# A change to a kernel

A Trainium2 kernel in Tile. Each change is traced through the code before it is run; then its result is given, and at the end why.

## The inputs

From the reference program:

~~~python
D_MODEL = 1024
BATCH = 1
SEQ = 1024
DEPTH = 2
DEC_BATCH = 8
DEC_SEQ = 16
PAST_LEN = 128
CHUNK = 64
N_A_LAYERS = DEPTH // 2
N_B_LAYERS = DEPTH - N_A_LAYERS
HG_EXPAND = 128
HG_HEADS = D_MODEL // HG_EXPAND
HG_K = HG_EXPAND
HG_V = D_MODEL // HG_HEADS
DA_HEADS = 8
DA_HEAD_DIM = D_MODEL // (2 * DA_HEADS)
DA_V_DIM = 2 * DA_HEAD_DIM
D_FF = 4 * D_MODEL
Q_BLOCK = 128
NORM_EPS = 1e-6
LAMBDA_STD = 0.1
kernel_name = 'yoco_hgrn2_diffattn_stream_step'
_drawn_inputs = setup_inputs
def setup_inputs(seed: int = 0) -> dict:
    key = jax.random.key(seed)
    ks = jax.random.split(key, 20)
    f32 = jnp.float32
    def w(k, shape, fan_in):
        return jax.random.normal(k, shape, f32) * (fan_in ** -0.5)
    def gain(k, shape):
        return 1.0 + 0.01 * jax.random.normal(k, shape, f32)
    return {
        'x_prompt': jax.random.normal(ks[0], (BATCH, SEQ, D_MODEL), f32),
        'x_sample': jax.random.normal(ks[1], (DEC_BATCH, DEC_SEQ, D_MODEL), f32),
        'cache_k': jax.random.normal(ks[2], (DEC_BATCH, PAST_LEN, DA_HEADS, 2, DA_HEAD_DIM), f32),
        'cache_v': jax.random.normal(ks[3], (DEC_BATCH, PAST_LEN, DA_HEADS, DA_V_DIM), f32),
        'state_hgrn': 0.5 * jax.random.normal(ks[4], (N_A_LAYERS, DEC_BATCH, HG_HEADS, HG_K, HG_V), f32),
        'norm_g': gain(ks[5], (DEPTH, 4, D_MODEL)),
        'w_hgrn_in': w(ks[6], (N_A_LAYERS, D_MODEL, 4 * D_MODEL), D_MODEL),
        'hgrn_lb_logits': 0.1 * jax.random.normal(ks[7], (N_A_LAYERS + 1, D_MODEL), f32),
        'hgrn_onorm_g': gain(ks[8], (N_A_LAYERS, D_MODEL)),
        'w_hgrn_out': w(ks[9], (N_A_LAYERS, D_MODEL, D_MODEL), D_MODEL),
        'kv_norm_g': gain(ks[10], (D_MODEL,)),
        'w_kv': w(ks[11], (D_MODEL, 2 * D_MODEL), D_MODEL),
        'w_dq': w(ks[12], (N_B_LAYERS, D_MODEL, D_MODEL), D_MODEL),
        'diff_lambda': LAMBDA_STD * jax.random.normal(ks[13], (N_B_LAYERS, 4, DA_HEAD_DIM), f32),
        'diff_subln_g': gain(ks[14], (N_B_LAYERS, DA_V_DIM)),
        'w_do': w(ks[15], (N_B_LAYERS, D_MODEL, D_MODEL), D_MODEL),
        'w_up': w(ks[16], (DEPTH, D_MODEL, D_FF), D_MODEL),
        'w_down': w(ks[17], (DEPTH, D_FF, D_MODEL), D_FF),
    }
def setup_inputs(seed=0):
    import zlib
    import numpy as np
    out = dict(_drawn_inputs(seed))
    spreads = {}
    factors = {'norm_g': 2.814,
     'hgrn_onorm_g': 7.478,
     'kv_norm_g': 5.824,
     'diff_lambda': 6.44,
     'diff_subln_g': 8.0}
    for name, (base, spread) in spreads.items():
        noise = np.random.default_rng([zlib.crc32(name.encode()), seed]).standard_normal(out[name].shape)
        drawn = base * np.exp(spread * noise) if base else spread * noise
        out[name] = __import__('jax').numpy.asarray(drawn.astype(out[name].dtype))
    for name, factor in factors.items():
        out[name] = (out[name] * factor).astype(out[name].dtype)
    return out
~~~

## The kernel

This version passes the check below. Parts that the changes do not touch are left out, as marked.

~~~python
import math
from contextlib import ExitStack
import concourse.bass as bass
import concourse.tile as tile
from concourse import mybir
from concourse.masks import make_identity
from concourse._compat import with_exitstack
F32 = mybir.dt.float32
F32R = mybir.dt.float32r
U8 = mybir.dt.uint8
BF16 = mybir.dt.bfloat16
AF = mybir.ActivationFunctionType
ALU = mybir.AluOpType
AX = mybir.AxisListType
PSUM = bass.MemoryType.PSUM
DRAM = bass.MemoryType.DRAM
P = 128
D = 1024
KT = D // P
NB = 9
NBP = 8
T = NB * P
TG = 384
NTG = T // TG
H = 8
# ... lines 26 to 28 left out
NP = NBP // 2
HT = NP * P
OPS = ("A11", "A12", "A22", "S1", "S2", "S3", "S4")
EPS = 1e-6
LEVELS = (1, 2, 4, 8, 16, 32, 64)
PIECES = ((0, 2, 1, 0, 1, 0), (1, 2, 1, 0, 2, 64), (2, 4, 2, 0, 2, 128), (4, 8, 4, 0, 4, 192),
          (8, 16, 8, 4, 8, 256), (8, 16, 8, 0, 4, 320), (16, 32, 16, 0, 16, 384))
BLOCKS = ((32, 512), (64, 576))
# ... lines 37 to 43 stand in the diff
FILL = (2, 0, 4, 0, 14)
AHEAD = 1
FIRST = (0, 1, 2, 3, 8, 4, 5, 6, 7)
# ... lines 47 to 52 left out
def view(ap, off, dims):
    return bass.AP(ap.tensor, ap.offset + off, [list(ap.ap[0])] + [list(d) for d in dims])
@with_exitstack
def tile_kernel(ctx, tc, x_prompt, x_sample, cache_k, cache_v, state_hgrn, norm_g, w_hgrn_in,
# ... lines 57 to 70 left out
    class Area:
        def __init__(self, stack, name, order="", **kw):
            self.stack, self.name, self.kw, self.pools, self.turns = stack, name, kw, {}, {}
            for tag in order.split():
                tag, _, n = tag.partition(":")
                if n:
                    self.turns[tag] = [0, int(n)]
                for i in range(int(n or 1)):
                    self.pool(tag + f"_{i}" * bool(n))
        def pool(self, tag):
            if tag not in self.pools:
                self.pools[tag] = self.stack.enter_context(
                    tc.tile_pool(name=f"{self.name}_{tag}", bufs=2, reuse_waits="tile", **self.kw))
            return self.pools[tag]
        def tile(self, shape, dtype, name, tag=None, **kw):
            tag = tag or name
            if tag in self.turns:
                i, n = self.turns[tag]
                self.turns[tag][0] = (i + 1) % n
                tag, kw = f"{tag}_{i}", dict(bufs=1)
            return self.pool(tag).tile(shape, dtype, tag=tag, name=name, **kw)
    cst = ctx.enter_context(tc.tile_pool(name="cst", bufs=1))
    glob = ctx.enter_context(tc.tile_pool(name="glob", bufs=1))
    dram = ctx.enter_context(tc.tile_pool(name="dram", bufs=1, space=DRAM))
# ... lines 95 to 101 stand in the diff
    def ps_aux(name):
        return ps[0].tile([P, 512], F32, tag="aux", name=name)
    def ps_wide(name):
        return ps[0].tile([P, 1024], F32, tag="wide", name=name)
    o_dr = [dram.tile([T, D], F32, tag=f"o{i}", name=f"o_dr{i}") for i in range(2)]
    h_dr = [dram.tile([T, D], F32, tag=f"h{i}", name=f"h_dr{i}") for i in range(3)]
    u_dr = [[dram.tile([NFP, P, HT], F32, tag=f"u{l}{c}", name=f"u_dr{l}{c}") for c in range(7)] for l in range(2)]
    us_dr = [[dram.tile([NFP, P, P], F32, tag=f"us{l}{c}", name=f"us_dr{l}{c}") for c in range(2)] for l in range(2)]
    t_dr = [[dram.tile([NFP, P, 512], F32, tag=f"td{l}{c}", name=f"t_dr{l}{c}") for c in range(2)] for l in range(2)]
    aTh = glob.tile([P, NB, KT, P], F32R, name="aTh")
    aTl = glob.tile([P, NB, KT, P], F32R, name="aTl")
    edge = ctx.enter_context(tc.tile_pool(name="edge", bufs=1, side="right"))
    edge.tile([P, 24], F32, name="edge")
    rings = [ExitStack()]
    wr = [Area(rings[0], "wr", "wst:2 whi:6 wlo:6", side="right")]
    def next_rings():
        rings[0].close()
        rings[0] = ExitStack()
        wr[0] = Area(rings[0], "wr", "wst:2 whi:6 wlo:6", side="right")
    pre = ctx.enter_context(ExitStack())
    prp = Area(pre, "pre", "mf raw tv mx e01 es  g0 jk ss rs_v rs_y rs_t "
               + " ".join(f"xb{b}" for b in reversed(range(NB))), side="right")
# ... lines 124 to 129 left out
    G_Q, G_KV, G_ON, G_SUB = 0, 8, 16, 24
    def load_w(src, a, n, gains=None, pool=None, sfx="", eng=None):
        pool = pool or wr[0]
        st = wr[0].tile([P, a, n], F32, tag="wst", name="wst", bufs=2)
# ... lines 134 to 139 left out
        lo = pool.tile([P, a, n], F32R, tag="wlo" + sfx, name="wlo", bufs=NW if not sfx else 1)
# ... lines 141 to 153 left out
        (eng or nc.vector).tensor_tensor(out=lo, in0=st, in1=hi.bitcast(F32), op=ALU.subtract)
        return hi, lo
    NW, NWO = 6, 5
    rsx = {}
    def rstd_of(ss, n, inv_d, pool, y=None):
        w = pool.tile([P, n], F32, tag="rs_v", name="rs_v", bufs=3)
        if y is None:
            y = pool.tile([P, n], F32, tag="rs_y", name="rs_y", bufs=3)
        t = pool.tile([P, n], F32, tag="rs_t", name="rs_t", bufs=3)
# ... lines 163 to 172 left out
    def sumsq(src, junk, pool):
        ss = pool.tile([P, 1], F32, tag="ss", name="ss", bufs=3)
        nc.scalar.activation(junk, src, AF.Square, accum_out=ss)
        return ss
    def bcast_gain(src, pool, bufs):
        g = pool.tile([P, D], F32, tag="gb", name="gb", bufs=bufs)
# ... lines 179 to 191 left out
    def half_T(src, hi, lo, tr=None, bank=None):
        tr = tr or (lambda o, i: nc.tensor.transpose(o, i, ident))
        pt = (bank or ps_aux)("pt").rearrange("p (k t) -> p k t", k=4)
        for k in range(4):
            tr(pt[:, k, :], src[:, k * P:(k + 1) * P])
        nc.scalar.copy(hi, pt)
        nc.vector.tensor_tensor(out=lo, in0=pt, in1=hi.bitcast(F32), op=ALU.subtract)
    def to_aT(a, b, psum=None, gain=None):
        for half in range(2):
# ... lines 201 to 215 left out
    def pre_norm(h, g2, junk, dst, pool, b):
        ss = sumsq(h, junk, pool)
# ... lines 218 to 240 left out
    def stats(blocks):
        ss = prp.tile([P, len(blocks)], F32, name="ss", bufs=4)
        for i, b in enumerate(blocks):
            jk = prp.tile([P, D], BF16, name="jk", bufs=1)
            nc.scalar.activation(jk, xb[b], AF.Square, accum_out=ss[:, i:i + 1])
        rs = rstd_of(ss, len(blocks), 1.0 / D, prp)
        for i, b in enumerate(blocks):
            rsx[b] = rs[:, i:i + 1]
    def norm_x(b):
        nc.vector.scalar_tensor_tensor(out=xb[b], in0=xb[b], scalar=rsx[b], in1=g0, op0=ALU.mult, op1=ALU.mult)
        to_aT(xb[b], b)
# ... lines 252 to 256 left out
    W0 = []
    g0 = prp.tile([P, D], F32, name="g0", bufs=1)
    for x in START.split():
        if x[0] == "x":
            load_x(int(x[1]))
        elif x[0] == "g":
# ... lines 263 to 268 stand in the diff
        elif x[0] == "r":
            r = 0
            for src in (hgrn_lb_logits[0:1], hgrn_lb_logits[1:2], norm_g[1:2, 0], kv_norm_g[None, :],
                        hgrn_onorm_g[0:1]):
                nc.sync.dma_start(out=raw[r:r + 8, :], in_=src.rearrange("o (a p) -> (o a) p", p=P))
                r += 8
            nc.sync.dma_start(out=raw[r:r + 1, :], in_=diff_subln_g)
        elif x[0] == "s":
# ... lines 277 to 280 left out
    for base, cm, st in ((0, 1, -16), (15, -1, 16)):
# ... lines 282 to 286 left out
    ssd = cst.tile([P, NBP, H], F32, name="ssd")
    rsd = cst.tile([P, NBP, H], F32, name="rsd")
# ... lines 289 to 292 left out
    gv = cst.tile([P, 33], F32, name="gv")
    mf = prp.tile([P, len(PIECES), 64], F32, name="mf", bufs=1)
    nc.gpsimd.memset(mf, 1.0)
    for li, (o, per, m, lo, hi, _) in enumerate(PIECES):
        v = mf[:, li, :].rearrange("p (j i) -> p j i", i=m)
        for base, cm, st in ((-lo, 1, -per), (hi - 1, -1, per)):
# ... lines 299 to 320 left out
    with ExitStack() as hs:
# ... lines 322 to 331 left out
        for h in range(H):
# ... lines 333 to 337 left out
            S = None
            for tg in range(NTG):
# ... lines 340 to 346 left out
                pf = ps_mm("pf")
# ... lines 348 to 361 left out
                V = hp.tile([P, 3, P], F32, name="V")
# ... lines 363 to 374 left out
                X = hp.tile([P, 3, 192], F32, name="X")
# ... lines 376 to 412 left out
                for c in range(3):
                    b = tg * 3 + c
                    cs = slice(c * P, (c + 1) * P)
                    smp = b == NBP
# ... lines 417 to 448 left out
                    else:
                        kt = hp.tile([P, P], F32, name="kt")
# ... lines 451 to 465 left out
                    if not smp:
# ... lines 467 to 475 left out
                        S = Sn
                        if b == NBP - 1:
                            nc.sync.dma_start(out=st_prompt[0, 0, h], in_=S)
                    else:
                        vh = hp.tile([P, P], F32R, name="vh", bufs=1)
                        vl = hp.tile([P, P], F32, tag="kt", name="vl")
                        nc.scalar.copy(vh, V[:, c, :])
                        nc.vector.tensor_tensor(out=vl, in0=V[:, c, :], in1=vh.bitcast(F32), op=ALU.subtract)
                        W1 = hp.tile([P, 2, 4, P], F32R, name="W1", bufs=1)
                        W2 = hp.tile([P, 4, P], F32R, name="W2", bufs=1)
# ... lines 486 to 497 left out
                        for q in range(2):
                            qr = slice(4 * q, 4 * q + 4)
                            own = slice(64 * q, 64 * q + 64)
                            nc.tensor.matmul(pw[:, qr, :], kst[:, q, :], W1[:, q], start=True, stop=False)
                            nc.tensor.matmul(pw[:, qr, :], kst[own, q, :], W2[own], start=False, stop=True)
                        nc.vector.tensor_tensor(out=Ss, in0=Ss, in1=pw, op=ALU.add)
                        nc.sync.dma_start(out=sto[h], in_=Ss)
    def out_weights(w, js, gains, pp):
        wv = w.rearrange("(k p) n -> p k n", p=P)
        W = {}
        for j in js:
            kr, nh = j % 4, j // 4
            W[kr, nh] = load_w(wv[:, 2 * kr:2 * kr + 2, nh * 512:(nh + 1) * 512], 2, 512, gains=gains and gains(kr),
                               eng=nc.gpsimd if gains is None else None, pool=pp if j >= NWO else None,
                               sfx=f"x{j}" if j >= NWO else "")
        return W
    def prepare(ob, b, o_src, osc, gain, pp, ts):
        nc.sync.dma_start(out=ob, in_=o_src[b * P:(b + 1) * P, :])
        rs = osc(ob, b, pp, ts)
        ov = ob.rearrange("p (h v) -> p h v", h=8)
        nc.vector.tensor_tensor(out=ov, in0=ov, in1=view(rs[:], 0, [(1, 8), (0, P)]), op=ALU.mult)
        to_aT(ob, b, ps_mm, gain)
    def out_half(o, W, nh, b):
        for k in range(KT):
            wt = W[k // 2, nh]
# ... lines 523 to 536 stand in the diff
                    prepare(block(b), b, o_src, osc, gain, pp, ts)
            order = LATE if early else range(NB)
            todo = [b for b in order if b not in early]
# ... lines 540 to 542 left out
            g1 = bcast_gain(g_post, pp, 2)
            g2 = bcast_gain(g_pre, pp, 2)
            done = set()
            for b in order:
                pm = ps_wide("pm")
                halves = [early[b]] if early.get(b) is not None else []
# ... lines 549 to 553 left out
                t = block(b) if b in early else blk[b]
                if early.get(b) is not None:
                    ss = ts.tile([P, 2], F32, name="ss", bufs=3)
                    for nh in range(2):
                        nc.scalar.activation(t[:, nh * 512:(nh + 1) * 512], halves[nh], AF.Square,
                                             accum_out=ss[:, nh:nh + 1])
                    nc.vector.tensor_tensor(out=ss[:, 0:1], in0=ss[:, 0:1], in1=ss[:, 1:2], op=ALU.add)
                    rs = rstd_of(ss[:, 0:1], 1, 1.0 / D, ts)
# ... lines 562 to 565 left out
                else:
                    rs = rstd_of(sumsq(pm, t, ts), 1, 1.0 / D, ts)
                    nc.vector.scalar_tensor_tensor(out=t, in0=pm, scalar=rs, in1=g1, op0=ALU.mult, op1=ALU.mult)
                hb = pp.tile([P, D], F32, tag="hb", name="hb", bufs=2)
                nc.sync.dma_start(out=hb, in_=h_old(b))
# ... lines 571 to 582 stand in the diff
        a11, a12, a21, a22 = e[:, 0:512], e[:, 512:D], o[:, 0:512], o[:, 512:D]
        tt = eng.tensor_tensor
        tt(out=a22, in0=a21, in1=a22, op=ALU.add)
        tt(out=a21, in0=a11, in1=a21, op=ALU.subtract)
        tt(out=a11, in0=a22, in1=a11, op=ALU.subtract)
        tt(out=a12, in0=a12, in1=a11, op=ALU.subtract)
        half_T(a11, aTh[:, j + NP, 0:4], aTl[:, j + NP, 0:4])
    def again(*a, **k):
        matmul(*a, skip_group_check=True, **k)
# ... lines 592 to 604 stand in the diff
                    return aTh[:, o:o + NP, k0 + k, :], aTl[:, o:o + NP, k0 + k, :]
                return SA[name][0][:, k, :], SA[name][1][:, k, :]
            def s_ops(name, src):
                n = name[1]
                SA[name] = h, lo = (R.tile([P, 4, HT], F32R, name=f"a{n}h", bufs=1),
# ... lines 610 to 616 stand in the diff
                for r, c in parts:
                    nc.scalar.copy(h[:, r, c], st[:, r, c])
                    nc.vector.tensor_tensor(out=lo[:, r, c], in0=st[:, r, c], in1=h[:, r, c].bitcast(F32),
                                            op=ALU.subtract)
                return h, lo
            r0, r1, c0, c1, ca = slice(0, 4), slice(4, 8), slice(0, P), slice(P, 2 * P), slice(0, 2 * P)
            def load(i):
# ... lines 624 to 632 stand in the diff
                tt(out=b21, in0=b21, in1=b22, op=ALU.subtract)
            W = {"P1": ("A11", 0, 0, 0), "P2": ("A12", 0, 1, 0), "P3": ("S4", 0, 1, 1), "P4": ("A22", 1, 1, 0),
                 "P5": ("S1", 1, 0, 0), "P6": ("S2", 1, 1, 1), "P7": ("S3", 1, 0, 1)}
            def prod(out, name, sets, start):
                a, s, r, c = W[name]
                wh, wl = sets[s]
                cs = slice(c * P, (c + 1) * P)
                for k in range(4):
                    mm3(out, (wh[:, 4 * r + k, cs], wl[:, 4 * r + k, cs]), a_op(a, k), start and k == 0,
                        k == 3, matmul if start else again)
            add = nc.vector.tensor_tensor
            def relu2(c):
                nc.scalar.activation(c, c, AF.Relu)
# ... lines 646 to 648 left out
            def cell(tag="c"):
                if tag == "c0" or not L:
                    return R.tile([P, HT], F32, name="c0", bufs=1)
                return L[0].tile([P, HT], F32, name="c", bufs=7)
            def h_sums(i, c11, c12, c21, c22):
                s1, s2, s4 = cell(), cell(), cell("c0")
                add(out=s1, in0=c21, in1=c22, op=ALU.add)
                add(out=s2, in0=s1, in1=c11, op=ALU.subtract)
                add(out=c21, in0=c11, in1=c21, op=ALU.subtract)
                add(out=s4, in0=c12, in1=s2, op=ALU.subtract)
                for n, c in (("S1", s1), ("S2", s2), ("S3", c21), ("S4", s4)):
# ... lines 660 to 671 stand in the diff
                        prod(X, op, sets, True)
                        p1 = R.tile([P, HT], F32, name="p1", bufs=1)
                        nc.scalar.copy(p1, X)
# ... lines 675 to 693 stand in the diff
                        Y = bank("Y")
                        prod(Y, op, sets, True)
                        u2 = R.tile([P, HT], F32, name="u2", bufs=1)
                        add(out=u2, in0=Y, in1=p1, op=ALU.add)
                        if pend is not None:
                            h_sums(i - 1, **pend)
                    elif op == "P5":
                        Z = bank("Z")
# ... lines 702 to 716 stand in the diff
                        for k in range(KT):
                            mm3(U[:, 0:2 * P], aT_blk(k, NBP), (wh[:, k, :], wl[:, k, :]), k == 0, k == KT - 1, matmul)
                        hs = R.tile([P, 2 * P], F32, name="hs", bufs=1)
                        nc.scalar.activation(hs, U[:, 0:2 * P], AF.Relu)
                        nc.gpsimd.tensor_tensor(out=hs, in0=hs, in1=hs, op=ALU.mult)
                    elif op == "P3":
                        prod(Z, op, sets, False)
                        c = C["c12"] = cell()
                        add(out=c, in0=Z, in1=u2, op=ALU.add)
                        relu2(c)
                        store(c, "A12", i)
                        pt = U[:, 2 * P:4 * P]
                        for s in range(2):
                            transpose(pt[:, s * P:(s + 1) * P], hs[:, s * P:(s + 1) * P])
# ... lines 731 to 734 left out
                        if nx is not None:
                            tset = split(nx, 2 * i + 3, [(r1, ca), (r0, ca)])
                    elif op == "P4":
                        prod(Y, op, sets, False)
                        c = C["c21"] = cell()
                        add(out=c, in0=Y, in1=p1, op=ALU.add)
# ... lines 741 to 743 left out
    PASSES = (("P1", "A11", "B11", 0), ("P2", "A12", "B21", 1), ("P5", "S1", "T1", 0), ("P3", "S4", "B22", 1),
              ("P6", "S2", "T2", None), ("P7", "S3", "T3", None), ("P4", "A22", "T4", None))
    SUMS = {"T1": ("B11", "B12"), "T2": ("B22", "T1"), "T3": ("B22", "B12"), "T4": ("B21", "T2")}
    late, left = [], []
    def to_operand(b, y, bank):
        for c in range(2):
            half_T(y[:, c] if len(y.shape) > 2 else y[:, c * 512:(c + 1) * 512],
                   aTh[:, b, 4 * c:4 * c + 4], aTl[:, b, 4 * c:4 * c + 4], transpose, bank)
    rest = ExitStack()
    def mlp_down(l, g_post, h_old, h_new, last):
        wd = w_down[l].rearrange("(i s p) n -> s p i n", s=2, p=P)
# ... lines 755 to 761 stand in the diff
            ysm = R.tile([P, 2, 512], F32, name="ysm", bufs=1)
            gp = nc.gpsimd.tensor_tensor
            vt = nc.vector.tensor_tensor
            def s_bank(name):
                return B.tile([P, 512], F32, name="S", bufs=2)
            def split(h, lo, st):
                nc.scalar.copy(h, st)
                vt(out=lo, in0=st, in1=h.bitcast(F32), op=ALU.subtract)
            H_ITEMS = [(p, c) for p in range(7) for c in range(NC // 2 if p == 6 else NC)]
            H_ITEMS += [(7, j) for j in range(NP)]
            hraw, Hop, Sop = {}, {}, {}
            def h_load(n):
# ... lines 774 to 776 left out
                hraw[n] = st = L.tile([P, 2, HT] if p < 7 else [P, NFP // 2, P], F32, tag="hst", name="hst", bufs=3)
# ... lines 778 to 793 left out
                    st = R.tile([P, 2, P], F32, name="sst", bufs=2)
# ... lines 795 to 806 left out
                st = R.tile([P, 2, 512], F32, name="wst" + x, bufs=3 if x == "a" else 2)
# ... lines 808 to 819 left out
            def w_split(m):
# ... lines 821 to 829 left out
                Wop[p, c, n] = [R.tile([P, 2, 512], F32R, name=f"w{z}", bufs=4) for z in "hl"]
                split(*Wop[p, c, n], st)
            gain, step = [], [0]
            def finish(b, y):
                if not gain:
                    g = R.tile([P, 2, 512], F32, name="gb", bufs=1)
                    nc.sync.dma_start(out=g.rearrange("p a n -> p (a n)"), in_=g_post.broadcast_to([P, D]))
                    gain.append(g)
                hb = R.tile([P, 2, 512], F32, name="hb", bufs=2)
# ... lines 839 to 846 stand in the diff
                if last:
                    return
                jk = R.tile([P, 2, 512], BF16, name="jk", bufs=1)
                ss = sumsq(hb, jk, R)
                rs = rstd_of(ss, 1, 1.0 / D, R)
                if b >= NBP - 2 and b < NBP:
                    left.append((b, hf, rs))
# ... lines 854 to 859 stand in the diff
                elif p == "P2":
                    nc.scalar.copy(aE[:, 0, j], o)
                elif p == "P5":
                    nc.scalar.copy(aO[:, 1, j], o)
                elif p == "P3":
                    nc.scalar.copy(aE[:, 1, j], o)
                elif p == "P6":
                    vt(out=aO[:, 0, j], in0=aO[:, 0, j], in1=o, op=ALU.add)
                    vt(out=aE[:, 1, j], in0=aE[:, 1, j], in1=aO[:, 0, j], op=ALU.add)
                    gp(out=aO[:, 1, j], in0=aO[:, 1, j], in1=aO[:, 0, j], op=ALU.add)
                elif p == "P7":
                    vt(out=aO[:, 1, j], in0=aO[:, 1, j], in1=o, op=ALU.add)
                elif p == "P4":
                    vt(out=aO[:, 0, j], in0=aO[:, 0, j], in1=o, op=ALU.add)
# ... lines 874 to 882 left out
            for pi, (p, an, bn, sh) in enumerate(PASSES):
                new = p in ("P1", "P5", "P6", "P7")
                if new:
                    O = [B.tile([P, 512], F32, name="D", bufs=6) for _ in range(NP)]
                if p in ("P1", "P5"):
                    smp = s_bank("S")
                mm = matmul if new else again
                tail = p == "P4"
                for c in range(NC // 2 if tail else NC):
                    (ah, al), (bh, bl) = Hop[pi, c], Wop[pi, c, bn]
                    for j in range(NP):
                        js = slice(j * P, (j + 1) * P)
                        for q in range(2):
                            mm3(O[j], (ah[:, q, js], al[:, q, js]), (bh[:, q], bl[:, q]), new and c == 0 and q == 0,
                                c == NC - 1 and q == 1, mm)
                        if c == NC - 1:
                            evac(p, j, O[j])
                    if sh is not None:
                        (sh_, sl_), (wh, wl) = Sop[pi, c], Wop[pi, c, "B12" if p == "P5" else bn]
                        for q in range(2):
                            mm3(smp, (sh_[:, q], sl_[:, q]), (wh[:, q], wl[:, q]), new and c == 0 and q == 0,
# ... lines 904 to 907 left out
                    for _ in range(2 if p == "P5" else 1):
                        w_load(nw + 5)
                        w_split(nw + 4)
                        nw += 1
# ... lines 912 to 917 stand in the diff
                    nc.scalar.copy(ysm[:, p == "P3"], smp)
                if p == "P6":
                    todo = [(b, aE[:, :, b]) for b in range(NP)]
                if p == "P3":
                    todo = [(NBP, ysm)]
                if tail:
                    for j in range(NP):
                        ah, al = Hop[7, j]
                        for q in range(NC):
                            bh, bl = Wop[pi, NC // 2 + q // 2, bn]
# ... lines 928 to 934 stand in the diff
        banks[0].close()
        mlp_up(l, blk, keep)
        mlp_down(l, g_post, h_old, h_new, last)
        if last:
            rest.close()
    def next_stage(place):
        for i, (b, hf, rs) in enumerate(left):
            nc.scalar.activation(place[:, i], hf, AF.Copy, scale=rs)
            late.append((b, place[:, i]))
        rest.close()
        next_rings()
# ... lines 946 to 952 stand in the diff
        if b < NBP:
            b0 = b // PAIR * PAIR
            if b0 not in scaled:
                scaled.add(b0)
                rstd_of(ssd[:, b0:b0 + PAIR, :].rearrange("p b h -> p (b h)"), 8 * PAIR, 1.0 / P, ts,
                        rsd[:, b0:b0 + PAIR, :].rearrange("p b h -> p (b h)"))
            return rsd[:, b, :]
        jk = pp.tile([P, D], F32, tag="hb", name="jk", bufs=2)
        nc.vector.tensor_tensor(out=jk, in0=ob, in1=ob, op=ALU.mult)
        ss = ts.tile([P, 8], F32, tag="ss8", name="ss8")
# ... lines 963 to 971 stand in the diff
        cvv = cache_v.rearrange("b s h d -> h s b d")
        dl = ap.tile([P, 4, 64], F32, name="dl", bufs=1)
        nc.sync.dma_start(out=dl, in_=diff_lambda.rearrange("o a d -> o (a d)").broadcast_to([P, 256]))
# ... lines 975 to 979 left out
        nc.vector.tensor_reduce(out=dsum, in_=dp, axis=AX.X, op=ALU.add)
# ... lines 981 to 985 left out
        nc.vector.tensor_tensor(out=view(fold[:], 0, [(32, 4), (1, 16)]),
                                in0=view(ident[:], 0, [(32, 4), (1, 16)]),
                                in1=view(ident[:], 16, [(32, 4), (1, 16)]), op=ALU.add)
        bm = ap.tile([P, 2, 8], F32, name="bm", bufs=1)
        nc.gpsimd.memset(bm, 1.0)
        for base, cm, st in ((0, 1, -32), (31, -1, 32)):
# ... lines 992 to 995 left out
        for base, cm, st in ((-16, 1, -32), (31, -1, 32)):
# ... lines 997 to 1000 left out
        nc.vector.tensor_reduce(out=cv, in_=c4, axis=AX.X, op=ALU.add)
        nc.vector.tensor_scalar(nl1, nlam, -1.0, None, op0=ALU.add)
        nc.vector.tensor_scalar(cv, cv, nl1, 1.0, op0=ALU.mult, op1=ALU.add)
        Qx = ap.tile([P, 8, 2, 16], F32, name="Qx", bufs=1)
        nc.gpsimd.memset(Qx, 0.0)
# ... lines 1006 to 1016 stand in the diff
                yield
# ... lines 1018 to 1024 stand in the diff
            pj = ps_mm(name)
            for k in range(KT):
# ... lines 1027 to 1032 left out
        def keys(h, b, pj):
            V, KS, kts = KVb[h]
            hc = slice(h * P, (h + 1) * P)
            kt = ap.tile([P, P], F32, name="kt", bufs=5) if b < NBP else ap.tile([P, P], F32, name="k8")
            nc.scalar.copy(kt, pj[:, 0:P])
            nc.vector.tensor_copy(V[:, b, :], pj[:, P:2 * P])
            nc.sync.dma_start(out=rows(kp, ks, b)[:, hc], in_=kt)
            nc.sync.dma_start(out=rows(vp, vs, b)[:, hc], in_=V[:, b, :])
            kts[b] = kt
        def stack(h, b):
            V, KS, kts = KVb[h]
# ... lines 1044 to 1053 left out
        def queries(h, b, pj):
            q2 = ap.tile([P, 2 * P], F32, tag="q2", name="q2", bufs=9)
            nc.scalar.copy(q2, pj[:, :2 * P])
            Qb[h, b] = Qb[h + 1, b] = q2
        Wo, early = {}, {}
# ... lines 1059 to 1062 left out
        tail = wo_loads()
# ... lines 1064 to 1067 left out
                hold.append(ap.tile([P, 2, D], F32, name="KS0", bufs=1))
# ... lines 1069 to 1074 left out
        def stream():
            for h in range(H):
                V = ap.tile([P, NB, P], F32, name=f"V{h % 2}", bufs=1)
                KS = ap.tile([P, 2, NBP * P], F32R, name=f"KS{h % 2}", bufs=1)
# ... lines 1079 to 1104 left out
        def qc_step(h, i):
            qq = Qd[h, i] = ap.tile([P, 2, 2, 64], F32, name="qq", bufs=3)
            nc.gpsimd.tensor_copy(qq, view(Qb[h, i][:], (h % 2) * P, [(64, 2), (0, 2), (1, 64)]))
        def q_step(h, i):
            pq = PSM["pqT"]("pqT")
            qq = Qd[h, i]
# ... lines 1111 to 1120 left out
        def s_step(h, i, c):
            n = (i + 1) * P
            qd = Qd[h, i]
            KS = KVb[h][1]
# ... lines 1125 to 1177 left out
        def sl_step(h, f):
            pK = Sk[h, f] = ap.tile([P, 4, P], F32, name="pK", bufs=1)
            nc.sync.dma_start(out=pK, in_=ckv[h][:, 4 * f:4 * f + 4, :])
        def sk_step(h, f):
            pK = Sk.pop((h, f))
            pV = ap.tile([P, 4, P], F32, name="pV", bufs=1)
            nc.sync.dma_start(out=pV, in_=cvv[h][:, 4 * f:4 * f + 4, :])
            KT_s = ap.tile([P, 4, P + 16], F32, name="KT_s", bufs=1)
# ... lines 1186 to 1190 left out
        def sn_step(h, f):
            KT_s = Sk[h, f][0]
# ... lines 1193 to 1203 left out
        def ss_step(h, f):
            KT_s, pV = Sk.pop((h, f))
# ... lines 1206 to 1212 left out
            pf = ap.tile([P, P + 16], F32, name="pf")
# ... lines 1214 to 1216 left out
            px = ap.tile([P, 8, 16], F32, name="px", bufs=1)
# ... lines 1218 to 1220 left out
        def sf_step(h, f):
            pf, px, pV = Sp.pop((h, f))
# ... lines 1223 to 1225 left out
            ws = ap.tile([P, 2, P], F32, name="ws", bufs=1)
            nc.scalar.copy(ws, pw[:, :2 * P].rearrange("p (x t) -> p x t", x=2))
            Sw[h, f] = (ws, pV)
        def sv_step(h, f):
            ws, pV = Sw.pop((h, f))
# ... lines 1231 to 1235 left out
            so = ap.tile([P, P], F32, name="so", bufs=1)
# ... lines 1237 to 1241 left out
        S = dict(k=sk_step, n=sn_step, s=ss_step, f=sf_step, v=sv_step, l=sl_step)
# ... lines 1243 to 1249 left out
        seq = [(h, i) for h in range(H) for i in range(NBP)]
        def at(step, g, *a):
# ... lines 1252 to 1267 left out
        for g in range(len(seq)):
# ... lines 1269 to 1271 left out
            for op in ORDER.split():
# ... lines 1273 to 1277 left out
                elif o == "s":
                    at(s_step, g + 1, int(a))
                elif o == "a":
                    keys_of(g + 2 + AHEAD)
                    at(qc_step, g + 2 + AHEAD)
                elif o == "q":
                    at(q_step, g + 2)
                elif o == "t":
                    at(t_step, g)
                elif o == "v":
                    at(v_step, g)
# ... lines 1289 to 1291 left out
                elif o == "k":
                    keys_of(g + 3)
                elif o == "m":
                    for x in SAMPLE[i].split():
                        if x[0] == a:
                            hh, f = h + int(x[2]) // 2, int(x[2]) % 2
                            if hh < H:
                                need((hh, "b", NBP))
# ... lines 1300 to 1306 stand in the diff
         ((1, 1024, 8, 128), "float32"), ((1, 1, 8, 128, 128), "float32"), ((8, 16, 8, 2, 64), "float32"),
         ((8, 16, 8, 128), "float32"), ((1, 8, 8, 128, 128), "float32")]
def kernel(**inputs):
# ... lines 1310 to 1326 left out
~~~

## The check

Each version is built for the chip and then run in the instruction-level simulator with its race detector on. The run must end, and the outputs must be finite and agree with the reference within bounds. A version can fail by a data race, a semaphore race, a deadlock, NaN or inf, wrong values, a read of memory that it has not written, or a refusal by the build. The simulator fills memory that was never written with NaN and refuses most reads of bytes that still belong to an earlier tile. Tile gives a tile its slot at its first write; tiles of one tag take their slots in the order in which the code first writes them, while other ready work may be reordered; a deadlock over slots is found when the kernel is built.

## Change 1, to the kernel above

~~~diff
--- before.py
+++ after.py
@@ -37,7 +37,7 @@
 LAM_INIT = 0.8 - 0.6 * math.exp(-0.3 * 1)
 QK_SCALE = 64 ** -0.5
 NEG = -1e30
-START = 'x0 g x1 x2 n0 n1 n2 r W0 W1 x3 x4 x5 W2 W3 x6 x7 x8 s36 s69'
+START = 'x0 g x1 x2 n0 s13 m1 m2 r W0 W1 x3 x4 x5 W2 W3 x6 x7 x8 s36 s69'
 POOL_MLP = {1, 3, 5, 7, 8}
 POOL_OUT = {4}
 STEP, OWN, SOWN, UNIT = 8.3, 0.76, 0.82, 0.65
@@ -95,7 +95,7 @@
     banks, ps = [None], [None]
     def next_banks():
         banks[0] = ExitStack()
-        ps[0] = Area(banks[0], "ps", "mm:2 aux:2 wide:2", space=PSUM)
+        ps[0] = Area(banks[0], "ps", "mm aux wide", space=PSUM)
     next_banks()
     def ps_mm(name):
         return ps[0].tile([P, 512], F32, tag="mm", name=name)
@@ -263,6 +263,8 @@
             nc.sync.dma_start(out=g0, in_=norm_g[0:1, 0].broadcast_to([P, D]))
         elif x[0] == "n":
             stats([int(x[1])])
+            norm_x(int(x[1]))
+        elif x[0] == "m":
             norm_x(int(x[1]))
         elif x[0] == "W":
             W0.append(load_in(0, int(x[1])))
@@ -523,14 +525,13 @@
             mm3(o, aT_blk(k, b), (wt[0][:, k % 2, :], wt[1][:, k % 2, :]), k == 0, k == KT - 1)
     def out_proj(w, gains, gain, o_src, osc, g_post, h_old, h_new, g_pre, order, W=None, early={}):
         keep = ExitStack()
-        ts, blk = Area(keep, "ts", "ss ss8 rs_v rs_y rs_t t:8"), {}
+        ts, blk = Area(keep, "ts", "ss ss8 rs_v rs_y rs_t t:9"), {}
         with ExitStack() as os_:
             pp = Area(os_, "op", order)
             W = dict(W or {})
             W.update(out_weights(w, range(len(W), 8), gains, pp))
             def block(b):
-                blk[b] = (ts.tile([P, D], F32, name="t", bufs=NBP) if b < NBP
-                          else pp.tile([P, D], F32, name="t8", bufs=1))
+                blk[b] = ts.tile([P, D], F32, name="t")
                 return blk[b]
             def prep(b):
                 if b not in early:
@@ -571,12 +572,14 @@
                 (nc.gpsimd if b in POOL_OUT else nc.vector).tensor_tensor(out=hb, in0=hb, in1=t, op=ALU.add)
                 nc.sync.dma_start(out=h_new[b * P:(b + 1) * P, :], in_=hb)
                 pre_norm(hb, g2, t, t, ts, b)
-                if b < NP or b == NBP:
+                done.add(b)
+                if b == NBP:
+                    continue
+                if b < NP:
                     half_T(t[:, 0:512], aTh[:, b, 0:4], aTl[:, b, 0:4])
                 half_T(t[:, 512:D], aTh[:, b, 4:8], aTl[:, b, 4:8])
-                done.add(b)
                 if b < NBP and b ^ NP in done:
-                    pair_sums(blk, b % NP, nc.vector if len(done) == NBP else nc.gpsimd)
+                    pair_sums(blk, b % NP, nc.vector if len(done) > NBP - 3 else nc.gpsimd)
         return blk, keep
     def pair_sums(blk, j, eng):
         e, o = blk[j], blk[j + NP]
@@ -592,13 +595,13 @@
     def mlp_up(l, blk, keep):
         wu = w_up[l].rearrange("(k p) n -> p k n", p=P)
         with ExitStack() as ms, ExitStack() as ls:
-            R = Area(ms, "ur", "wst s0h s0l s1h s1l a4h a1h a1l a3h a3l a4l p1 u2 u3 c0 hs", side="right")
-            B = Area(ms, "ub", "X U Y:3 Z:3", space=PSUM)
+            R = Area(ms, "ur", "wst s0h s0l s1h s1l a4h a1h a1l a3h a3l a4l p1 u2 c0 hs", side="right")
+            B = Area(ms, "ub", "X U Y:2 Z:2 T:2", space=PSUM)
             L = []
             SA = {}
             mk = {"A11": (0, 0), "A12": (0, 4), "S2": (NP, 0), "A22": (NP, 4)}
             def bank(tag):
-                return B.tile([P, 512], F32, name=tag, bufs=1 if tag in "XU" else 3)
+                return B.tile([P, 512], F32, name=tag, bufs=1)
             def a_op(name, k):
                 if name in mk:
                     o, k0 = mk[name]
@@ -610,7 +613,7 @@
                                     R.tile([P, 4, HT], F32R, name=f"a{n}l", bufs=1))
                 for j in range(NP):
                     c = slice(j * P, (j + 1) * P)
-                    half_T(src(j), h[:, :, c], lo[:, :, c], transpose, lambda n: bank("YZ"[j % 2]))
+                    half_T(src(j), h[:, :, c], lo[:, :, c], transpose, lambda n: bank("T"))
             def split(st, n, parts):
                 a = L[0] if n % 3 == 2 else R
                 h, lo = [a.tile([P, KT, 2 * P], F32R, name=f"s{n % 3}{x}", bufs=1) for x in "hl"]
@@ -624,9 +627,9 @@
                 st = R.tile([P, KT, 2 * P], F32, name="wst", bufs=1)
                 nc.sync.dma_start(out=st, in_=wu[:, :, 2 * i * P:(2 * i + 2) * P])
                 return st
-            def sums(st):
+            def sums(st, eng):
                 b11, b12, b21, b22 = [st[:, 4 * r:4 * r + 4, c * P:(c + 1) * P] for r in range(2) for c in range(2)]
-                tt = nc.gpsimd.tensor_tensor
+                tt = eng.tensor_tensor
                 tt(out=b11, in0=b12, in1=b11, op=ALU.subtract)
                 tt(out=b12, in0=b22, in1=b12, op=ALU.subtract)
                 tt(out=b22, in0=b22, in1=b11, op=ALU.subtract)
@@ -660,12 +663,12 @@
                     store(c, n, i)
             st = load(0)
             raw = split(st, 0, [(r0, c0), (r0, c1), (r1, c0), (r1, c1)])
-            sums(st)
+            sums(st, nc.vector)
             tset = pend = nx = None
             for i in range(NFP):
                 sets = (raw, tset)
                 C = {}
-                seq = "P1 P2 T ops P6 P5 P7 smp P3 P4" if i == 0 else "P1 P6 P2 P5 P7 smp P3 P4"
+                seq = "P1 P2 T S1 P6 S3 P5 S4 P7 smp P3 P4" if i == 0 else "P1 P6 P2 P5 P7 smp P3 P4"
                 for op in seq.split():
                     if op == "P1":
                         X = bank("X")
@@ -675,19 +678,30 @@
                         if i > 0:
                             nx = load(i + 1) if i + 1 < NFP else None
                     elif op == "P2":
-                        prod(X, op, sets, False)
                         c = C["c11"] = cell()
-                        nc.scalar.activation(c, X, AF.Relu)
+                        if i == 0:
+                            V = bank("Z")
+                            prod(V, op, sets, True)
+                            add(out=c, in0=V, in1=p1, op=ALU.add)
+                            nc.scalar.activation(c, c, AF.Relu)
+                        else:
+                            prod(X, op, sets, False)
+                            nc.scalar.activation(c, X, AF.Relu)
                         nc.gpsimd.tensor_tensor(out=c, in0=c, in1=c, op=ALU.mult)
                         store(c, "A11", i)
                     elif op == "T":
                         tset = split(st, 1, [(r1, ca), (r0, ca)])
                         sets = (raw, tset)
                         nx = load(1)
-                    elif op == "ops":
-                        s_ops("S1", lambda j: blk[j + NP][:, 512:D])
-                        s_ops("S3", lambda j: blk[j + NP][:, 0:512])
-                        s_ops("S4", lambda j: blk[j][:, 512:D])
+                    elif op == "S1":
+                        s_ops(op, lambda j: blk[j + NP][:, 512:D])
+                    elif op == "S3":
+                        s_ops(op, lambda j: blk[j + NP][:, 0:512])
+                    elif op == "S4":
+                        s_ops(op, lambda j: blk[j][:, 512:D])
+                        for z in range(2):
+                            half_T(blk[NBP][:, z * 512:(z + 1) * 512], aTh[:, NBP, 4 * z:4 * z + 4],
+                                   aTl[:, NBP, 4 * z:4 * z + 4], transpose, lambda n: bank("T"))
                         keep.close()
                         L.append(Area(ls, "ul", "s2h s2l c:7 hT"))
                     elif op == "P6":
@@ -702,15 +716,14 @@
                         prod(Z, op, sets, True)
                     elif op == "P7":
                         prod(Y, op, sets, False)
-                        u3 = R.tile([P, HT], F32, name="u3", bufs=1)
-                        add(out=u3, in0=Y, in1=p1, op=ALU.add)
                         c = C["c22"] = cell()
-                        add(out=c, in0=Z, in1=u3, op=ALU.add)
+                        add(out=c, in0=Y, in1=p1, op=ALU.add)
+                        add(out=c, in0=c, in1=Z, op=ALU.add)
                         relu2(c)
                         store(c, "A22", i)
                         if nx is not None:
                             raw = split(nx, 2 * i + 2, [(r0, ca), (r1, ca)])
-                            sums(nx)
+                            sums(nx, nc.gpsimd)
                     elif op == "smp":
                         U = bank("U")
                         wh, wl = sets[0]
@@ -755,7 +768,7 @@
         NC = NFP // 2
         with ExitStack() as ms:
             L = Area(ms, "dl", "hst:3 aO")
-            R = Area(rest, "dr", "wsta:3 aE gb wstb:2 sst:2 ysm jk wh:4 wl:4 hb:2 ss rs_v rs_y rs_t", side="right")
+            R = Area(rest, "dr", "wsta:3 aE gb wstb:2 sst:2 ysm jk wh:4 wl:4 hb:2 ss sh rs_v rs_y rs_t", side="right")
             B = Area(ms, "db", "D:6 S:2", space=PSUM)
             aO = L.tile([P, 2, NP, 512], F32, name="aO", bufs=1)
             aE = R.tile([P, 2, NP, 512], F32, name="aE", bufs=1)
@@ -839,8 +852,13 @@
                 hf = hb.rearrange("p a n -> p (a n)")
                 nc.sync.dma_start(out=hf, in_=h_old[b * P:(b + 1) * P, :])
                 jk = R.tile([P, 2, 512], BF16, name="jk", bufs=1)
-                ss = sumsq(y, jk, R)
-                (nc.gpsimd if b in POOL_MLP else nc.vector).tensor_tensor(out=y, in0=y, in1=gain[0], op=ALU.mult)
+                if b in half:
+                    ss = sumsq(y[:, 0], jk[:, 0], R)
+                    nc.vector.tensor_tensor(out=y[:, 0], in0=y[:, 0], in1=gain[0][:, 0], op=ALU.mult)
+                    nc.vector.tensor_tensor(out=ss, in0=ss, in1=half[b], op=ALU.add)
+                else:
+                    ss = sumsq(y, jk, R)
+                    (nc.gpsimd if b in POOL_MLP else nc.vector).tensor_tensor(out=y, in0=y, in1=gain[0], op=ALU.mult)
                 rs = rstd_of(ss, 1, 1.0 / D, R)
                 nc.vector.scalar_tensor_tensor(out=hb, in0=y, scalar=rs, in1=hb, op0=ALU.mult, op1=ALU.add)
                 nc.sync.dma_start(out=rows(yp, ys, b) if last else h_new[b * P:(b + 1) * P, :], in_=hf)
@@ -854,6 +872,12 @@
                     return
                 nc.scalar.activation(y, hb, AF.Copy, scale=rs)
                 late.append((b, y, step[0]))
+            half = {}
+            def second_half(b, y):
+                jk = R.tile([P, 2, 512], BF16, name="jk", bufs=1)
+                half[b] = R.tile([P, 1], F32, name="sh", bufs=NP)
+                nc.scalar.activation(jk[:, 0], y[:, 1], AF.Square, accum_out=half[b])
+                nc.gpsimd.tensor_tensor(out=y[:, 1], in0=y[:, 1], in1=gain[0][:, 1], op=ALU.mult)
             def evac(p, j, o):
                 if p == "P1":
                     nc.scalar.copy(aO[:, 0, j], o)
@@ -912,6 +936,8 @@
                     step[0] += 1
                     if late and late[0][2] < step[0] - 2:
                         to_operand(*late.pop(0)[:2], s_bank)
+                    if tail:
+                        second_half(NP + c, aO[:, :, c])
                     if todo and c % 3 == 1:
                         finish(*todo.pop(0))
                 if p in ("P2", "P3"):
@@ -928,7 +954,7 @@
                             mm3(O[j], (ah[:, q], al[:, q]), (bh[:, q % 2], bl[:, q % 2]), False, q == NC - 1, mm)
                         evac(p, j, O[j])
                         finish(NP + j, aO[:, :, j])
-                        while late and late[0][0] < NP + j - 1:
+                        while late and (late[0][0] < NP or j == NP - 1):
                             to_operand(*late.pop(0)[:2], s_bank)
     def mlp(l, blk, keep, g_post, h_old, h_new, last):
         rings[0].close()
@@ -946,7 +972,7 @@
         next_banks()
     blk, keep = out_proj(w_hgrn_out[0], lambda kr: [gv[:, G_ON + 2 * kr + i:G_ON + 2 * kr + i + 1] for i in range(2)],
              None, o_dr[0], lambda ob, b, pp, ts: rstd_of(ssh[:, b, :], 8, 1.0 / P, ts), norm_g[0:1, 1], lambda b: rows(xp, xs, b), h_dr[0],
-             norm_g[0:1, 2], "whix5 wlox5 whix6 wlox6 whix7 wlox7 gb:2 hb:2 t8")
+             norm_g[0:1, 2], "whix5 wlox5 whix6 wlox6 whix7 wlox7 gb:2 hb:2")
     mlp(0, blk, keep, norm_g[0:1, 3], h_dr[0], h_dr[1], False)
     scaled = set()
     def scale_heads(ob, b, pp, ts):
@@ -963,9 +989,8 @@
         nc.vector.tensor_reduce(out=ss, in_=jk.rearrange("p (h v) -> p h v", h=8), axis=AX.X, op=ALU.add)
         return rstd_of(ss, 8, 1.0 / P, ts)
     with ExitStack() as as_:
-        ap = Area(as_, "at", "kt q2 k8 KS0 V0 pK KT_s qq pf px ws so Qx KS1")
+        ap = Area(as_, "at", "q2 kt so KS0 V1 pf px ws KT_s V0 k8 Qx KS1")
         next_stage(ap.tile([P, 2, D], F32, name="KS1", bufs=1))
-        ap.pool("V1")
         wk = w_kv.rearrange("(k p) n -> p k n", p=P)
         wqv = w_dq[0].rearrange("(k p) n -> p k n", p=P)
         ckv = cache_k.rearrange("b s h c d -> h s b (c d)")
@@ -1006,11 +1031,13 @@
         PSM = {n: (ps_aux if n in AUX.split() else ps_mm) for n in ('pqT','kps','ptk','pn','pws','pos','scs')}
         KVb, Qb = {}, {}
         WT, ready = {}, set()
+        def per_row(g):
+            return [gv[:, g + i:g + i + 1] for i in range(4)]
         def loads(h):
             out = WT.setdefault(h, ([], []))
             for kh in range(2):
                 kr = slice(4 * kh, 4 * kh + 4)
-                gs = view(gv[:], G_KV + 4 * kh, [(1, 4), (0, 2 * P)])
+                gs = per_row(G_KV + 4 * kh) if h == 0 else view(gv[:], G_KV + 4 * kh, [(1, 4), (0, 2 * P)])
                 out[0].append(load_w([(lambda s: s[:, :, 0:P], wk[:, kr, h * P:(h + 1) * P]),
                                       (lambda s: s[:, :, P:2 * P], wk[:, kr, D + h * P:D + (h + 1) * P])],
                                      4, 2 * P, gains=gs))
@@ -1018,7 +1045,7 @@
             if h % 2 == 0:
                 for kh in range(2):
                     kr = slice(4 * kh, 4 * kh + 4)
-                    gs = view(gv[:], G_Q + 4 * kh, [(1, 4), (0, 2 * P)])
+                    gs = per_row(G_Q + 4 * kh) if h == 0 else view(gv[:], G_Q + 4 * kh, [(1, 4), (0, 2 * P)])
                     out[1].append(load_w(wqv[:, kr, h * P:(h + 2) * P], 4, 2 * P, gains=gs))
                     yield
         def project(w, b, name):
@@ -1300,7 +1327,7 @@
                                 S[x[1]](hh, f)
     blk, keep = out_proj(w_do[0], None, gv[:, G_SUB:G_SUB + 1], o_dr[1], scale_heads, norm_g[1:2, 1],
              lambda b: h_dr[1][b * P:(b + 1) * P, :], h_dr[2], norm_g[1:2, 2],
-             "whix5 wlox5 whix6 wlox6 whix7 wlox7 gb:2 hb:2 t8", Wo, early)
+             "whix5 wlox5 whix6 wlox6 whix7 wlox7 gb:2 hb:2", Wo, early)
     mlp(1, blk, keep, norm_g[1:2, 3], h_dr[2], None, True)
 _INS = ['x_prompt', 'x_sample', 'cache_k', 'cache_v', 'state_hgrn', 'norm_g', 'w_hgrn_in', 'hgrn_lb_logits', 'hgrn_onorm_g', 'w_hgrn_out', 'kv_norm_g', 'w_kv', 'w_dq', 'diff_lambda', 'diff_subln_g', 'w_do', 'w_up', 'w_down']
 _OUTS = [((1, 1024, 1024), "float32"), ((8, 16, 1024), "float32"), ((1, 1024, 8, 2, 64), "float32"),
~~~

### Trace

1. Hunks in order.
 - START: separate statistics for blocks 1 and 2 become `s13 m1 m2`.
 - `ps` Area: pairs of one-slot pools become three two-slot pools.
 - `n`/`m`: `norm_x` gains its own letter.
 - `out_proj`: block 8's `t8` (pool `op`) becomes a ninth `t` (pool `ts`). Block 8 skips its transposes, and `pair_sums` picks its engine differently.
 - `mlp_up`: tag `u3` goes, banks become `X U Y:2 Z:2 T:2`, `sums` takes an engine, the i=0 order is new, P2 is separate at i=0, `ops` is split, and block 8's transposes sit in S4.
 - `mlp_down`: tag `sh`, `half`, `second_half`, a split `finish`, and a new tail drain of `late`.
 - Attention: pool order of `at`, and `per_row` gains for h=0.
 - Both order strings lose `t8`.

2. START. Is `rsx[1]` written before `m1`? `norm_x` reads `scalar=rsx[b]`, which `stats` fills. The body of `s` is left out; existing entries `s36` and `s69` go through it, and `n` carries its own `stats` call. x1, x2 and g0 are loaded before `s13`. `ss` has bufs=4 and stats now runs four times (n0, s13, s36, s69), formerly five. `rs_y` has three slots: n0's dies at norm_x(0) and s13's at m2, before s69. Nothing is held in a circle.

3. `ps`. "mm aux wide" leaves `turns` empty, so each tile goes to a bufs=2 pool: 2 + 2 + 2·2 = 8 banks, as before. Could a held bank now block another? Either of two slots may serve the next tile, where formerly the alternation forced a particular one. Waits for one particular slot go, though the tiles of one tag now take their slots in one code order; a deadlock from that looks unlikely.

4. `out_proj`. `block(b)` takes `t_0`..`t_8` in call order, one-slot pools. Each b calls it once: in `prep` when not early, otherwise early in the loop (`t = block(b) if b in early`). Nine calls, nine slots, no reuse. `done.add(b)` comes before `continue`, so 8 still counts. For b<8, `b ^ NP in done` tests the partner, never b itself. With the threshold `> NBP - 3` VectorE takes later pairs; operands are SBUF slices of the same blocks, legal on both engines.

5. Who writes aTh block 8 now? The S4 branch calls `half_T(blk[NBP][...], aTh[:, NBP, 4*z:4*z+4], ...)` for z=0,1, covering k 0..7, ahead of `keep.close()`. Its reader is `smp` (`aT_blk(k, NBP)`), two operators later in "S4 P7 smp". `blk[8]` lives in `ts`, which `keep` holds; the old `op` pool would already be closed. So the move of t8 and the late read fit together.

6. Space while `ts` and R overlap, in bytes per partition.
 - aTh and aTl: 2·36864 = 73728.
 - R: wst 8192, s0/s1 4·8192, a1/a3/a4 6·8192, p1, u2, c0 6144, hs 1024, making 97280.
 - Nine t: 36864.
 - Sum 207872. The Trainium skill's SBUF page leaves about 208 KiB after descriptor scratch, so about 5,000 remain.
 - Small tags: edge 96, the `ss`/`rs` tags a few hundred, and in `cst` ssd 256, rsd 256, gv 132.
 - The other `cst` tiles are in left-out lines, so the total cannot be closed. Growth is 4096 − 2048 = 2048. A residual risk stays, with no printed line showing an overflow.

7. PSUM in `mlp_up`: 1+1+2+2+2 = 8 banks. Trip i=0:
 - P1 fills X, then p1 copies it. P2 starts its own group in Z_0 (`prod(V, op, sets, True)`), and c11 = V + p1, then Relu: the same sum formerly accumulated in X.
 - T sets `tset`. S1 fills a1h/a1l through T_0, T_1, T_0, T_1. P6 uses mk's S2 and starts Y_0; u2 = Y + p1.
 - S3, then P5 starts Z_1 with S1's operands. S4 fills a4. P7 reads S3 and P3 reads S4, each written earlier.
 - Open groups Y_0 and Z_1 share no bank with the T transposes, so the PSUM page's rule on a `first_mm` clearing another group's bits is not touched.
 Trip i=1: P2 accumulates in X as before; Z returns to Z_0, whose V was read long ago. Last trip: only `nx is None` differs, unchanged.

8. c22 without u3: `add(out=c, in0=Y, in1=p1)` then `in1=Z`. Each VectorE instruction has one PSUM input, and the value Y+p1+Z is the same. P4 adds into Y only later in code. `cell()` for c22 comes after L exists; only c11 at i=0 lands in `c0`, as before. `sums(st, nc.vector)` follows raw's split reads of st, and `T` reads it after.

9. `second_half`. D_FF 4096 gives 32 row tiles, paired NFP=16, NC=8, so the tail loop runs c=0..3, blocks 4..7. Is `aO[:, 1, c]` final? P5 writes it, P6 and P7 add; P4 touches only `aO[:, 0, j]`. Final, yes. Is gain loaded? `finish` of block 8 runs in P6, before P4. Square is taken before the gain multiply, on both halves, and `finish` adds `half[b]`. `half` holds four `sh` tiles, bufs=4. For blocks 0..3 and 8 the else branch stands. GpSimd touches only SBUF.

10. `late` drain. Operand writes go to aTh block b; do unread hidden operands sit there? No H-operand tag appears in the L or R orders, so Hop may lie in aTh; its placement is left out. New: at j=0 block 3 goes too (formerly j=1), while 4 and 5 wait to j=3 (formerly j=2, 3). Only block 3 moves earlier. In eight-block rotation item 51, `Hop[6,3]`, would use block 3 and be read at c=3, with items 52..55 in blocks 4..7; that is compatible, not proved. aO and hb remain allocated until then, and `left` still takes 6 and 7.

11. Attention. V1 enters through the order instead of `ap.pool("V1")`; pK, qq, pV are made by `pool()` on first use. `per_row` gives four [P,1] columns of gv, the same factors as the view's (1,4) steps; the list form already appears in the hgrn `gains` lambda. The branch of `load_w` is left out.

12. Weighing. No certain fault was met. The riskiest new access is `smp` reading aTh block 8 after its transposes moved, closed by S4's `half_T` before `keep.close()`. The leftovers are the 2048-byte growth and the block-3 drain. The forecast is a pass.

Verdict before the run: it passes the check (chance of passing: 77 in 100).

### Result

The version passed the check. It also gave the right result on a Trainium2 chip.

## Why change 1 passed

A near version deadlocked:

~~~text
DeadlockException: Deadlock detected!
Tile wst_9268 (needed by I-9269, InstDMACopy from kernel.py::628) is waiting for a slot of tag 'wst' (without tag= or offset=, a tile's tag is its name) of pool 'ur_wst' (bufs=1); all of that tag's slots are held by wst_8974.
Tile Y_9066 (needed by I-9067, InstMatmult from kernel.py::189) is waiting for a slot of tag 'Y_2' of pool 'ub_Y_2' (bufs=1); all of that tag's slots are held by Y_9006.
If the tiles on a line above must be live at the same time, raise bufs= for their tag or give some of them another tag.
  line 1350, in kernel: with tile.TileContext(nc, schedule_with_timeline_sim=True) as tc:
~~~

From that version to this one:

~~~diff
--- before.py
+++ after.py
@@ -597,10 +597,10 @@
         with ExitStack() as ms, ExitStack() as ls:
             R = Area(ms, "ur", "wst s0h s0l s1h s1l a4h a1h a1l a3h a3l a4l p1 u2 c0 hs", side="right")
-            B = Area(ms, "ub", "X U Y:3 Z:3", space=PSUM)
+            B = Area(ms, "ub", "X U Y:2 Z:2 T:2", space=PSUM)
             L = []
             SA = {}
             mk = {"A11": (0, 0), "A12": (0, 4), "S2": (NP, 0), "A22": (NP, 4)}
             def bank(tag):
-                return B.tile([P, 512], F32, name=tag, bufs=1 if tag in "XU" else 3)
+                return B.tile([P, 512], F32, name=tag, bufs=1)
             def a_op(name, k):
                 if name in mk:
@@ -614,5 +614,5 @@
                 for j in range(NP):
                     c = slice(j * P, (j + 1) * P)
-                    half_T(src(j), h[:, :, c], lo[:, :, c], transpose, lambda n: bank("YZ"[j % 2]))
+                    half_T(src(j), h[:, :, c], lo[:, :, c], transpose, lambda n: bank("T"))
             def split(st, n, parts):
                 a = L[0] if n % 3 == 2 else R
@@ -702,5 +702,5 @@
                         for z in range(2):
                             half_T(blk[NBP][:, z * 512:(z + 1) * 512], aTh[:, NBP, 4 * z:4 * z + 4],
-                                   aTl[:, NBP, 4 * z:4 * z + 4], transpose, lambda n: bank("YZ"[z]))
+                                   aTl[:, NBP, 4 * z:4 * z + 4], transpose, lambda n: bank("T"))
                         keep.close()
                         L.append(Area(ls, "ul", "s2h s2l c:7 hT"))
~~~

The place that could most easily have broken is the first trip of `mlp_up`, order "P1 P2 T S1 P6 S3 P5 S4 P7 smp P3 P4". P6 opens `Y` and P5 opens `Z`. `Y` is read again in P7 and P4, `Z` in P7 and P3, all after S4. Transposes now run between these.

In the near version `bank("YZ"[j % 2])` gave transposes the accumulators' tags over three slots. Counting `Y`: S1 takes Y_0 and Y_1, P6 takes Y_2, S3 takes Y_0 and Y_1, so S4's j=0 wants Y_2. The message names exactly that: Y_9066 waits for 'Y_2', held by Y_9006 (likely P6's tile). P6's bank is freed only after P4. P7's and P4's products are chained by `pin` in code order behind S4's transposes; P7's `cell()` also comes from `L`, opened after `keep.close()`, which follows S4's reads of `blk`, and P3 needs S4's operands. The circle closes. wst_8974 is likely `load(1)`: its split number 2 also goes to `L[0]`, so the next `wst` waits too.

Here `bank("T")` serves all the transposes of S1, S3 and S4, each bank freed once `half_T` has read it out (P3's transposes stay in `U`). `Y` is taken once per trip; `Z` twice in trip 0, V in Z_0 and P5 in Z_1. The rule, slots at first write in code order, is the check's text; the pair is the message's.

The trace in hindsight. Step 7 decided it only in part: its T_0, T_1, Y_0, Z_1 count is right and shows the transposes apart from the open groups. It used this only to exclude `first_mm` clearing; the slot cycle, the real risk, was never asked about.

False: step 8, "only c11 at i=0 lands in `c0`". `s4` in `h_sums` is `cell("c0")` and lands there too.

The pass settles step 6's open total (about 5,000 bytes beyond 207872, `cst` partly left out) and step 10's early drain of block 3 for the tested run. Step 2 rested on the left-out body of `s`, step 10 on a guessed eight-block rotation, step 11 on a left-out branch of `load_w`.

To carry over. When short-lived transposes are moved between the opening and the last read of a PSUM accumulator, count the slot turns of every shared tag in code order, and check whether the holder's release depends on the waiting tile.
